# A change to a kernel

A Trainium2 kernel in Tile. Each change is traced through the code before it is run; then its result is given, and at the end why.

## The inputs

From the reference program:

~~~python
D_MODEL = 1024
BATCH = 1
SEQ = 2048
DEPTH = 1
CHUNK = 64
Q_BLOCK = 128
MEM_LEN = 256
EPS = 1e-6
MLA_HEADS = 4
MLA_Q_RANK = 256
MLA_KV_RANK = 128
MLA_NOPE = 64
MLA_ROPE = 32
MLA_V = 128
ROPE_THETA = 10000.0
FOX_HEADS = 4
FOX_DIM = 64
CHK_HEADS = 4
CHK_DIM = 64
CHK_LEFT = 8
BAND = (CHK_LEFT + 1) * CHUNK
REL_MAX = 128
REL_SIZE = (CHUNK - 1) + REL_MAX + 1
A_WIDTH = MLA_HEADS * MLA_V
B_WIDTH = FOX_HEADS * FOX_DIM
C_WIDTH = CHK_HEADS * CHK_DIM
MIX_WIDTH = A_WIDTH + B_WIDTH + C_WIDTH
IN_SIZES = (MLA_Q_RANK, MLA_KV_RANK, MLA_ROPE,
            B_WIDTH, B_WIDTH, B_WIDTH, FOX_HEADS,
            C_WIDTH, C_WIDTH, C_WIDTH)
IN_WIDTH = sum(IN_SIZES)
IN_SPLIT_POINTS = tuple(int(v) for v in np.cumsum(IN_SIZES)[:-1])
CROSS_HEADS = 4
CROSS_DIM = 128
CROSS_WIDTH = CROSS_HEADS * CROSS_DIM
FFN_HIDDEN = ((-(-(8 * D_MODEL) // 3) + 255) // 256) * 256
kernel_name = 'hybrid_mla_fox_chunkrel_block'
_drawn_inputs = setup_inputs
def setup_inputs(seed: int = 0) -> dict:
    key = jax.random.key(seed)
    ks = jax.random.split(key, 24)
    def nrm(k, shape, fan_in):
        return jax.random.normal(k, shape, jnp.float32) * (fan_in ** -0.5)
    def gain(k, shape):
        return 1.0 + 0.05 * jax.random.normal(k, shape, jnp.float32)
    L = DEPTH
    return {
        'x': jax.random.normal(ks[0], (BATCH, SEQ, D_MODEL), jnp.float32),
        'mem': jax.random.normal(ks[1], (BATCH, MEM_LEN, D_MODEL), jnp.float32),
        'norm_mix': gain(ks[2], (L, D_MODEL)),
        'w_in': nrm(ks[3], (L, D_MODEL, IN_WIDTH), D_MODEL),
        'q_norm': gain(ks[4], (L, MLA_Q_RANK)),
        'w_uq': nrm(ks[5], (L, MLA_Q_RANK, MLA_HEADS * (MLA_NOPE + MLA_ROPE)), MLA_Q_RANK),
        'kv_norm': gain(ks[6], (L, MLA_KV_RANK)),
        'w_ukv': nrm(ks[7], (L, MLA_KV_RANK, MLA_HEADS * (MLA_NOPE + MLA_V)), MLA_KV_RANK),
        'f_bias': jax.random.uniform(ks[8], (L, FOX_HEADS), jnp.float32, minval=1.0, maxval=4.0),
        'rel_bias': 0.3 * jax.random.normal(ks[9], (L, CHK_HEADS, REL_SIZE), jnp.float32),
        'out_norm': gain(ks[10], (L, MIX_WIDTH)),
        'w_o': nrm(ks[11], (L, MIX_WIDTH, D_MODEL), MIX_WIDTH),
        'norm_cross': gain(ks[12], (L, D_MODEL)),
        'norm_mem': gain(ks[13], (L, D_MODEL)),
        'w_cq': nrm(ks[14], (L, D_MODEL, CROSS_WIDTH), D_MODEL),
        'w_ckv': nrm(ks[15], (L, D_MODEL, 2 * CROSS_WIDTH), D_MODEL),
        'w_co': nrm(ks[16], (L, CROSS_WIDTH, D_MODEL), CROSS_WIDTH),
        'norm_ffn': gain(ks[17], (L, D_MODEL)),
        'w_gu': nrm(ks[18], (L, D_MODEL, 2 * FFN_HIDDEN), D_MODEL),
        'w_down': nrm(ks[19], (L, FFN_HIDDEN, D_MODEL), FFN_HIDDEN),
        'final_norm': gain(ks[20], (D_MODEL,)),
    }
def setup_inputs(seed=0):
    import zlib
    import numpy as np
    out = dict(_drawn_inputs(seed))
    spreads = {}
    factors = {'norm_cross': 8.0, 'norm_mem': 8.0, 'norm_ffn': 8.0}
    for name, (base, spread) in spreads.items():
        noise = np.random.default_rng([zlib.crc32(name.encode()), seed]).standard_normal(out[name].shape)
        drawn = base * np.exp(spread * noise) if base else spread * noise
        out[name] = jnp.asarray(drawn.astype(out[name].dtype))
    for name, factor in factors.items():
        out[name] = (out[name] * factor).astype(out[name].dtype)
    return out
~~~

## The kernel

This version passes the check below. Parts that the changes do not touch are left out, as marked.

~~~python
from contextlib import ExitStack
import concourse.bass as bass
import concourse.tile as tile
from concourse import mybir
from concourse.masks import make_identity
from concourse._compat import with_exitstack
F32 = mybir.dt.float32
F32R = mybir.dt.float32r
BF16 = mybir.dt.bfloat16
AF = mybir.ActivationFunctionType
ALU = mybir.AluOpType
PSUM = bass.MemoryType.PSUM
P = 128
S = 2048
D = 1024
KT = D // P
MEM = 256
EPS = 1e-6
NCH = 4
CH = 512
HALF = 1024
FF = 2816
NF = FF // P
BIG = 1.0e30
MLA_SCALE = 96.0 ** -0.5
CROSS_SCALE = 128.0 ** -0.5
@with_exitstack
def kernel_body(ctx: ExitStack, tc: tile.TileContext, a: dict, out: bass.AP, dbg=None):
    nc = tc.nc
    dbg = dbg or {}
    def f32(ap):
        return ap.bitcast(F32)
    def pool(es, name, **k):
        return es.enter_context(tc.tile_pool(name=name, bufs=1, reuse_waits="tile", **k))
    def scratch(shape, name):
        if name in dbg:
            return dbg[name]
        return tc.dram_tile(shape, F32, name=name)
    s_mqn = [[scratch([2, P, CH], f"s_mqn{m}_{c}") for c in range(NCH)] for m in range(2)]
    s_mqr = [scratch([2, P, CH], f"s_mqr{c}") for c in range(NCH)]
    s_mk = [[scratch([2, P, CH], f"s_mk{m}_{c}") for c in range(NCH)] for m in range(2)]
    s_kpe = [scratch([2, 32, CH], f"s_kpe{c}") for c in range(NCH)]
    s_mv = [scratch([2, CH, 512], f"s_mv{c}") for c in range(NCH)]
    s_qk = [[scratch([2, P, CH], f"s_qk{m}_{c}") for c in range(NCH)] for m in range(8)]
    s_fcv = [scratch([CH, 8, P], f"s_fcv{c}") for c in range(NCH)]
    s_cum = scratch([2, 2, 4, 16, P], "s_cum")
    s_ck = scratch([2, P, 4, MEM], "s_ck")
    s_cv = scratch([2, P, 2, 512], "s_cv")
    s_y = [scratch([CH, D], f"s_y{c}") for c in range(NCH)]
    s_x2 = [scratch([CH, D], f"s_x2_{c}") for c in range(NCH)]
# ... lines 51 to 57 stand in the diff
    ident = const.tile([P, P], F32, name="ident")
    make_identity(nc, ident)
    mask_d = const.tile([P, CH], F32, name="mask_d")
    nc.gpsimd.memset(mask_d, 0.0)
    nc.gpsimd.affine_select(out=mask_d[:, CH - P:CH], in_=mask_d[:, CH - P:CH], pattern=[[-1, P]],
                            compare_op=ALU.is_ge, fill=BIG, base=0, channel_multiplier=1)
    gains = const.tile([P, 48], F32, name="gains")
    G_MIX, G_OUT, G_CROSS, G_MEM, G_Q, G_KV = 0, 8, 16, 24, 32, 34
    lf = const.tile([P, 16, 4], F32, name="lf")
    s_mask = scratch([8, CH], "s_mask")
    nc.scalar.dma_start(gains[:, 0:35], a["gains"])
    def mm3(ps, pairs, start=True, stop=True):
        seq = []
        for (lh, ll), (rh, rl) in pairs:
            seq += [(lh, rh), (lh, rl), (ll, rh)]
        n = len(seq)
        for i, (l, r) in enumerate(seq):
            nc.tensor.matmul(ps, l, r, start=start and i == 0, stop=stop and i == n - 1)
    epsc = const.tile([P, 1], F32, name="epsc")
    nc.vector.memset(epsc, EPS)
    def rms_newton(ss, sizes):
        n = len(sizes)
        rs = sp.tile([P, 4], F32, name="rms_rs", tag="rms_rs", bufs=4)
        nt = sp.tile([P, 4], F32, name="rms_nt", tag="rms_nt", bufs=4)
        runs = [(0, n)] if len(set(sizes)) == 1 else [(i, i + 1) for i in range(n)]
        for i, j in runs:
            nc.scalar.activation(rs[:, i:j], ss[:, i:j], AF.Ln, bias=epsc, scale=1.0 / sizes[i])
            nc.vector.tensor_scalar(out=nt[:, i:j], in0=ss[:, i:j], scalar1=-0.5 / sizes[i], scalar2=-0.5 * EPS,
                                    op0=ALU.mult, op1=ALU.add)
        nc.scalar.activation(rs[:, 0:n], rs[:, 0:n], AF.Exp, scale=-0.5)
        nc.vector.tensor_mul(nt[:, 0:n], nt[:, 0:n], rs[:, 0:n])
        nc.vector.tensor_mul(nt[:, 0:n], nt[:, 0:n], rs[:, 0:n])
        nc.vector.tensor_scalar(out=nt[:, 0:n], in0=nt[:, 0:n], scalar1=1.5, scalar2=None, op0=ALU.add)
        return rs, nt
    def rms_scale(src, segs, junk, small):
        ss = small.tile([P, 4], F32, name="rms_ss", tag="rms_ss", bufs=4)
        for i, (lo, hi) in enumerate(segs):
            nc.scalar.activation(junk[:, lo:hi], src[:, lo:hi], AF.Square, accum_out=ss[:, i:i + 1])
        return rms_newton(ss, [hi - lo for lo, hi in segs])
    def rms_rows(src, segs, dst, small, junk=None):
        rs, nt = rms_scale(src, segs, dst if junk is None else junk, small)
        for i, (lo, hi) in enumerate(segs):
            nc.vector.tensor_scalar(out=dst[:, lo:hi], in0=src[:, lo:hi], scalar1=rs[:, i:i + 1],
                                    scalar2=nt[:, i:i + 1], op0=ALU.mult, op1=ALU.mult)
    def transpose_split(hts, goff, hpool, ppool, tag, bufs, ptag="tp", pbufs=2):
# ... lines 103 to 106 left out
    def transpose_steps(hts, goff, hpool, ppool, tag, bufs, ptag="tp", pbufs=2):
        hs, ls = [], []
        n = len(hts) * P
        def one(kt):
            ps = ppool.tile([P, CH], F32, name="tr_ps", tag=ptag, bufs=pbufs)
            for t, ht in enumerate(hts):
# ... lines 113 to 116 left out
            nc.scalar.mul(th, ps[:, 0:n], g)
            nc.vector.scalar_tensor_tensor(out=tl, in0=ps[:, 0:n], scalar=g, in1=f32(th),
                                           op0=ALU.mult, op1=ALU.subtract)
            hs.append(th)
            ls.append(tl)
        return [lambda kt=kt: one(kt) for kt in range(KT)], (hs, ls)
    def split(raw, hi, lo):
        nc.vector.tensor_copy(hi, raw)
        nc.gpsimd.tensor_sub(lo, raw, f32(hi))
    def split_ps(ps, hi, lo):
        nc.scalar.copy(hi, ps)
        nc.vector.tensor_sub(lo, ps, f32(hi))
    with ExitStack() as es:
        xp = pool(es, "p1x")
        op = pool(es, "p1o")
        hp = pool(es, "p1h")
        wp = pool(es, "p1w")
        stp = pool(es, "p1st")
        pp = pool(es, "p1p", space=PSUM)
        BLK = [420, 512, 512, 512]
        def load_wk(b, k, home=None):
            if home:
                wh, wl = home
            else:
                wh = wp.tile([P, 512], F32R, name=f"wh{b}", tag="wh", bufs=11)
                wl = wp.tile([P, 512], F32R, name=f"wl{b}", tag="wl", bufs=11)
            wr = wp.tile([P, 512], F32, name=f"wr{b}", tag="wr", bufs=4)
# ... lines 144 to 147 left out
            nc.vector.tensor_copy(wh[:, 0:o], wr[:, 0:o])
            eng = nc.gpsimd if k % 2 else nc.vector
            eng.tensor_sub(wl[:, 0:o], wr[:, 0:o], f32(wh[:, 0:o]))
            return wh, wl
        def load_block(b):
            return [load_wk(b, k) for k in range(KT)]
        def load_x(c, src=None, n=CH, goff=G_MIX):
            hs, ls = [], []
            def one(k):
                r = xp.tile([P, CH], F32, name="xr", tag="xr", bufs=3)
                nc.sync.dma_start(r[:, 0:n], (a["xT"] if src is None else src)[k * P:(k + 1) * P, c * CH:c * CH + n])
# ... lines 159 to 161 left out
                nc.scalar.mul(th, r[:, 0:n], g)
                nc.vector.scalar_tensor_tensor(out=tl, in0=r[:, 0:n], scalar=g, in1=f32(th), op0=ALU.mult,
                                               op1=ALU.subtract)
                hs.append(th)
                ls.append(tl)
            return [lambda k=k: one(k) for k in range(KT)], (hs, ls)
        rcol = [sp.tile([P, 4], F32, name=f"rcol{i}") for i in range(5)]
# ... lines 169 to 171 left out
        def stats(c, src=None, n=4):
            ss = sp.tile([P, 4], F32, name="ss", tag="rms_ss", bufs=4)
            for t in range(n):
                ht = xp.tile([P, D], F32, name="ht", tag="ht", bufs=2)
                r0 = c * CH + t * P if src is None else t * P
                nc.sync.dma_start(ht, (a["x"][0] if src is None else src)[r0:r0 + P, :])
                nc.scalar.activation(ht, ht, AF.Square, accum_out=ss[:, t:t + 1])
            rs, nt = rms_newton(ss, [D] * n)
            nc.vector.tensor_mul(rcol[c][:, 0:n], rs[:, 0:n], nt[:, 0:n])
            dg[c] = op.tile([P, 4, P], F32, name="dg", tag="dg", bufs=1)
            for t in range(n):
                nc.vector.tensor_scalar(out=dg[c][:, t, :], in0=ident, scalar1=rcol[c][:, t:t + 1], scalar2=None,
                                        op0=ALU.mult)
        def spread_rows(c, n=4):
            ps = pp.tile([P, CH], F32, name="rb", tag="tp", bufs=2)
# ... lines 187 to 189 left out
            nc.scalar.copy(rb[:, 0:n * P], ps[:, 0:n * P])
            return rb
        def mla_weights():
            r1 = xp.tile([P, 2, 4, P], F32, name="r1", tag="ht", bufs=2)
# ... lines 194 to 197 left out
            r2 = xp.tile([P, 768], F32, name="r2", tag="ht", bufs=2)
# ... lines 199 to 210 left out
        def round_masks():
            mr = xp.tile([8, 2, CH], F32, name="mr", tag="ht", bufs=2)
# ... lines 213 to 218 left out
        def store2(dst, sh, sl, rows=P, eng=None):
            for i, x in enumerate((sh, sl)):
                (eng or nc.sync).dma_start(dst[i], f32(x[0:rows, :]))
        def block0(c, hT, w):
            hh, hl = hT
# ... lines 224 to 226 left out
            def pair(k, t):
                ts = slice(t * P, (t + 1) * P)
                return (hh[k][:, ts], hl[k][:, ts]), (w[k][0][:, 0:n], w[k][1][:, 0:n])
            def tile_(t):
                ps = pp.tile([P, CH], F32, name="mm", tag="mm", bufs=3)
                mm3(ps[:, 0:n], [pair(k, t) for k in range(KT)])
                finish(t, ps)
            def first():
                ps = [pp.tile([P, CH], F32, name="mm", tag="mm", bufs=3) for _ in range(3)]
                ps.append(pp.tile([P, CH], F32, name="m2", tag="m2", bufs=3))
                for k in range(KT):
                    for t in range(4):
                        mm3(ps[t][:, 0:n], [pair(k, t)], start=k == 0, stop=k == KT - 1)
                for t in range(4):
                    finish(t, ps[t])
            def finish(t, ps):
                ck = op.tile([P, 420], F32, name="ck", tag="ck", bufs=2)
                nc.scalar.mul(ck, ps[:, 0:n], rcol[c][:, t:t + 1])
                cq = op.tile([P, 384], F32, name="cq", tag="cq", bufs=4)
                rms_rows(ck, [(0, 256), (256, 384)], cq, sp)
                nc.gpsimd.tensor_copy(kr[:, t, :], ck[:, 384:416])
                nc.gpsimd.tensor_copy(lf[:, c * 4 + t, :], ck[:, 416:420])
                cn.append(cq)
            return ([lambda t=t: tile_(t) for t in range(4)] if c else [first]), (kr, cn)
        def mla(c, kr, cn, mw):
# ... lines 252 to 258 left out
            def rope_k():
                t1 = op.tile([P, 4, 16], F32, name="t1", tag="t1", bufs=2)
                t2 = op.tile([P, 4, 16], F32, name="t2", tag="t2", bufs=2)
                x1, x2 = kr[:, :, 0:16], kr[:, :, 16:32]
                nc.gpsimd.tensor_mul(t1, x1, cosk)
                nc.gpsimd.tensor_mul(t2, x2, sink)
                nc.gpsimd.tensor_sub(kp[:, :, 0:16], t1, t2)
                t3 = op.tile([P, 4, 16], F32, name="t3", tag="t1", bufs=2)
                t4 = op.tile([P, 4, 16], F32, name="t4", tag="t2", bufs=2)
                nc.gpsimd.tensor_mul(t3, x1, sink)
                nc.gpsimd.tensor_mul(t4, x2, cosk)
                nc.gpsimd.tensor_add(kp[:, :, 16:32], t3, t4)
            def turn_c(j):
                ps = pp.tile([P, CH], F32, name="cTp", tag="tp", bufs=2)
# ... lines 273 to 277 left out
                nc.scalar.mul(th, ps, g)
                nc.vector.scalar_tensor_tensor(out=tl, in0=ps, scalar=g, in1=f32(th), op0=ALU.mult, op1=ALU.subtract)
                cT.append((th, tl))
            def turn_k():
                ps = pp.tile([P, CH], F32, name="kpT", tag="tp", bufs=2)
# ... lines 283 to 287 left out
            def queries(m):
                ps = pp.tile([P, CH], F32, name="m2", tag="m2", bufs=3)
                mm3(ps, [((uqh[:, k, m, :], uql[:, k, m, :]), cT[k]) for k in range(2)])
# ... lines 291 to 294 left out
            def rope_q():
                for m in range(2):
                    ps = pp.tile([P, CH], F32, name="m2", tag="m2", bufs=3)
                    mm3(ps, [((uqh[:, k, 2 + m, :], uql[:, k, 2 + m, :]), cT[k]) for k in range(2)])
                    r = op.tile([P, CH], F32, name="r", tag=f"r{m}", bufs=1)
                    nc.vector.tensor_mul(r, ps, tab[:, m, :])
                    rr.append(r)
                nc.vector.tensor_add(rr[0], rr[0], rr[1])
            def rope_q2():
                sh, sl = stage("st")
                nc.scalar.copy(sh, rr[0])
                nc.gpsimd.tensor_sub(sl, rr[0], f32(sh))
                store2(s_mqr[c], sh, sl)
            def keys(m):
                ps = pp.tile([P, CH], F32, name="m2", tag="m2", bufs=3)
                mm3(ps, [((ukh[:, m * P:(m + 1) * P], ukl[:, m * P:(m + 1) * P]), cT[2])])
# ... lines 311 to 313 left out
            def vals(t):
                ts = slice(t * P, (t + 1) * P)
                ps = pp.tile([P, CH], F32, name="m2", tag="m2", bufs=3)
                mm3(ps, [((cT[2][0][:, ts], cT[2][1][:, ts]), (ukh[:, 256:768], ukl[:, 256:768]))])
# ... lines 318 to 324 left out
        def block1(c, hT, w, t):
            hh, hl = hT
            ts = slice(t * P, (t + 1) * P)
            ps = pp.tile([P, CH], F32, name="mm", tag="mm", bufs=3)
            mm3(ps, [((hh[k][:, ts], hl[k][:, ts]), w[k]) for k in range(KT)])
# ... lines 330 to 332 left out
            nc.scalar.mul(sv[:, :, 0:64], psv, rc)
            nc.vector.scalar_tensor_tensor(out=sv[:, :, 64:128], in0=psv, scalar=rc, in1=f32(sv[:, :, 0:64]),
                                           op0=ALU.mult, op1=ALU.subtract)
            nc.sync.dma_start(s_fcv[c][t * P:(t + 1) * P, :, :], f32(sv))
        kept = []
        def keep(*store):
            kept.append(store)
            if len(kept) > 1:
                store2(*kept.pop(0), eng=nc.scalar)
        def block23(b, c, hT, w, last=False):
            hh, hl = hT
            def tile_(m):
                ms = slice(m * P, (m + 1) * P)
                ps = pp.tile([P, CH], F32, name="mm", tag="mm", bufs=3)
                mm3(ps, [((w[k][0][:, ms], w[k][1][:, ms]), (hh[k], hl[k])) for k in range(KT)])
                sh, sl = stage("st")
                r = stp.tile([P, CH], F32, name="r", tag="rq", bufs=1)
                nc.vector.scalar_tensor_tensor(out=r, in0=ps, scalar=-0.125 if m < 2 else 1.0, in1=rb[c], op0=ALU.mult,
                                               op1=ALU.mult)
                nc.scalar.copy(sh, r)
                nc.gpsimd.tensor_sub(sl, r, f32(sh))
                (keep if last else store2)(s_qk[(b - 2) * 4 + m][c], sh, sl)
            return [lambda m=m: tile_(m) for m in range(4)]
        def forget():
            fp = op
            fb = fp.tile([P, 4], F32, name="fb")
            nc.scalar.dma_start(fb, a["f_bias"].partition_broadcast(P).rearrange("p o f -> p (o f)"))
# ... lines 360 to 363 left out
            nc.vector.tensor_scalar(out=u, in0=z, scalar1=-1.0, scalar2=None, op0=ALU.mult)
            nc.vector.tensor_tensor(out=v, in0=z, in1=u, op=ALU.min)
            nc.scalar.activation(e, v, AF.Exp)
            nc.vector.tensor_scalar(out=u, in0=e, scalar1=1.0, scalar2=None, op0=ALU.add)
            nc.vector.tensor_scalar(out=v, in0=u, scalar1=-1.0, scalar2=None, op0=ALU.add)
            nc.vector.tensor_sub(v, e, v)
            nc.scalar.activation(e, u, AF.Ln)
            nc.vector.reciprocal(u, u)
# ... lines 372 to 380 left out
            p1 = pp.tile([P, CH], F32, name="fg1", tag="m2", bufs=3)
            nc.tensor.matmul(p1[:, 0:64], tri, zf, start=True, stop=True)
            p2 = pp.tile([P, CH], F32, name="fg2", tag="m2", bufs=3)
# ... lines 384 to 418 left out
        for half in range(2):
# ... lines 420 to 450 left out
        hh, hl = hm
        rm = spread_rows(4, 2)
        for t in range(2):
            ts = slice(t * P, (t + 1) * P)
# ... lines 455 to 472 left out
    with ExitStack() as es:
# ... lines 474 to 478 left out
        pp = pool(es, "app", space=PSUM)
# ... lines 480 to 539 left out
        BT = {}
# ... lines 541 to 549 left out
        def scores(u):
# ... lines 551 to 556 left out
            def plan(t):
# ... lines 558 to 563 left out
                def piece(done, n, first):
# ... lines 565 to 574 left out
                    while b < n:
# ... lines 576 to 580 left out
                        dst = ps[:, b * P:(b + run) * P]
                        if kind == "M":
                            rows = 100 if c == g else 96
                            seq = [(u.qa[0:rows, qs], kk[0][0:rows, ks]), (u.qa[0:96, qs], kk[1][0:96, ks]),
                                   (u.qb[0:96, qs], kk[0][0:96, ks])]
                        else:
                            seq = [(u.qa[:, qs], kk[0][:, ks]), (u.qb[:, qs], kk[1][:, ks])]
# ... lines 588 to 591 left out
                    dst = v.pt[:, done * P:done * P + w]
# ... lines 593 to 599 left out
                    else:
                        b0 = (k0 - (i - 4) + done) * P
                        add = mask_d[:, CH - w:CH] if kind == "F" else BT[h][:, b0:b0 + w]
# ... lines 603 to 606 left out
                def exp():
                    nc.scalar.activation(v.pt[:, 0:nk * P], v.pt[:, 0:nk * P], AF.Exp, bias=v.prev, scale=-1.0,
                                         accum_out=u.l[:, t:t + 1])
# ... lines 610 to 622 left out
        cnt = [0]
        def values(u):
# ... lines 625 to 635 left out
            def tr(b):
                t0, t1 = cover(b)
                ps = pp.tile([P, CH], F32, name="tp", tag="tp", bufs=4)
# ... lines 639 to 641 left out
                hi = ptp.tile([P, CH], F32R, name="pth", tag="pth", bufs=6)
                lo = ptp.tile([P, CH], F32R, name="ptl", tag="ptl", bufs=6)
                cs = slice(t0 * P, t1 * P)
# ... lines 645 to 654 left out
            def pv(b):
                hi, lo, cs = pts.pop(b)
                kv = KV[kind, h, b // 4]
                vs = slice((b % 4) * P, (b % 4 + 1) * P)
                if b == blocks[0]:
                    st.ps = pp.tile([P, CH], F32, name="pv", tag="pv", bufs=1)
                if kind == "M":
                    seq = [(kv[2][:, vs], hi), (kv[3][:, vs], hi), (kv[2][:, vs], lo)]
                else:
                    seq = [(kv[2][:, vs], hi), (kv[2][:, vs], lo)]
                for j, (l, r) in enumerate(seq):
                    nc.tensor.matmul(st.ps[:, cs], l, r[:, cs], start=b == blocks[0] and j == 0,
                                     stop=b == blocks[-1] and j == len(seq) - 1)
            def fin():
                u.osb = ptp.tile([P, CH], F32, name="osb", tag="osb", bufs=2)
                nc.scalar.copy(u.osb, st.ps)
            def out():
                rl = sp.tile([P, 4], F32, name="rl", tag="rl", bufs=4)
                nc.vector.reciprocal(rl, u.l)
                ps = pp.tile([P, CH], F32, name="tp", tag="tp", bufs=4)
# ... lines 675 to 682 left out
                else:
                    ys = ptp.tile([P, 4, n], F32, name="ys", tag="ys", bufs=1)
                    nc.scalar.copy(ys, o[:, :, 0:64])
# ... lines 686 to 690 left out
            for b in blocks:
                def f(b=b):
                    tr(b)
                    pend.append(lambda: pv(b))
                    if b == blocks[-1]:
                        pend.append(fin)
# ... lines 697 to 700 left out
                steps.append(((t1 - t0) * (1 + (3 if kind == "M" else 2) / 4), f))
# ... lines 702 to 711 left out
        held = [("M", 3, 3)]
        order = [o for o in order if o not in held] + held
        def pre(n):
# ... lines 715 to 719 left out
            units.append(prep(kind, h, g))
# ... lines 721 to 725 left out
        for _, s in scores(units[0]):
            s()
        bias_tab(0)
        def spread(steps):
            tot = sum(c for c, _ in steps) or 1
            r, acc = [], 0
            for c, f in steps:
                r.append(((acc + c / 2) / tot, f))
                acc += c
            return r
        for n in range(len(order)):
            if n + AHEAD < len(order):
                pre(n + AHEAD)
            A = scores(units[n + 1]) if n + 1 < len(order) else []
            B = values(units[n])
            seq = [(x, 0, f) for x, f in spread(A)] + [(x, 1, f) for x, f in spread(B)]
            for _, _, f in sorted(seq, key=lambda z: z[:2]):
# ... lines 743 to 752 left out
    with ExitStack() as es:
        xp = pool(es, "ox")
        wp = pool(es, "ow")
        hp = pool(es, "oh")
        rp = pool(es, "or")
        pp = pool(es, "opp", space=PSUM)
        def loadw(src, tag, bufs, k):
            n = src.shape[1]
            th = wp.tile([P, n], F32R, name="wh_", tag=tag + "h", bufs=bufs)
            tl = wp.tile([P, n], F32R, name="wl_", tag=tag + "l", bufs=bufs)
            r = wp.tile([P, n], F32, name="wraw", tag="wraw", bufs=2)
# ... lines 764 to 767 left out
        def load_wq(k):
            th, tl = wqp.tile([P, 512], F32R, name=f"wqh{k}"), wqp.tile([P, 512], F32R, name=f"wql{k}")
            r = wp.tile([P, 512], F32, name="wraw", tag="wraw", bufs=2)
# ... lines 771 to 773 left out
        def load_y(c):
            hts = []
            for t in range(2):
                yt = xp.tile([P, D], F32, name="yt", tag="yt", bufs=3)
                nc.scalar.dma_start(yt, s_y[c // 2][(c % 2) * 256 + t * P:(c % 2) * 256 + (t + 1) * P, :])
                ht = xp.tile([P, D], F32, name="yht", tag="ht", bufs=4)
                rms_rows(yt, [(0, 512), (512, 768), (768, 1024)], ht, sp)
                hts.append(ht)
            return transpose_split(hts, G_OUT, hp, pp, "yT", 16, pbufs=2)
# ... lines 783 to 786 left out
        for c in range(8):
            hh, hl = yT.pop(c)
# ... lines 789 to 796 left out
            for t in range(2):
                ts = slice(t * P, (t + 1) * P)
                r0 = c * 256 + t * P
                rr = slice(r0 % CH, r0 % CH + P)
                xt = rp.tile([P, D], F32, name="xt", tag="xt", bufs=3)
                nc.sync.dma_start(xt, a["x"][0][r0:r0 + P, :])
                for n in range(2):
                    ns = slice(n * 512, (n + 1) * 512)
                    ps = pp.tile([P, CH], F32, name="mm", tag="mm", bufs=6)
                    mm3(ps, [((hh[k][:, ts], hl[k][:, ts]), (wo[k][0][:, ns], wo[k][1][:, ns])) for k in range(KT)])
                    nc.vector.tensor_add(xt[:, ns], ps, xt[:, ns])
                nc.scalar.dma_start(s_x2[c // 2][rr, :], xt)
                ht = rp.tile([P, D], F32, name="xh", tag="xh", bufs=2)
                rms_rows(xt, [(0, D)], ht, sp)
                nc.sync.dma_start(s_h2[c // 2][rr, :], ht)
    with ExitStack() as es:
        xp = pool(es, "cx")
        hp = pool(es, "ch")
        ap_ = pool(es, "ca")
        rp = pool(es, "cr")
        wp = pool(es, "cw")
        pp = pool(es, "cpp", space=PSUM)
        def load_x2(c):
            hts = []
            for t in range(4):
                ht = xp.tile([P, D], F32, name="ht", tag="ht", bufs=4)
                nc.sync.dma_start(ht, s_h2[c][t * P:(t + 1) * P, :])
                hts.append(ht)
            return hts
        def turn(hts):
            return transpose_split(hts, G_CROSS, hp, pp, "xT", 8)
        def cq(h, xT):
            hs = slice(h * P, (h + 1) * P)
            ps = pp.tile([P, CH], F32, name="cq", tag="q", bufs=1)
            mm3(ps, [((wq[k][0][:, hs], wq[k][1][:, hs]), (xT[0][k], xT[1][k])) for k in range(KT)])
# ... lines 832 to 835 left out
        def soft(h, q):
            qh, ql = q
            pt = ap_.tile([P, 4, MEM], F32, name="cp", tag="cp", bufs=2)
            m = sp.tile([P, 4], F32, name="cm", tag="cm", bufs=2)
            l = sp.tile([P, 4], F32, name="cl", tag="cl", bufs=2)
            for t in range(4):
                ts = slice(t * P, (t + 1) * P)
                if t % 2 == 0:
                    ps = pp.tile([P, 2, MEM], F32, name="cs", tag="s", bufs=2)
                mm3(ps[:, t % 2, :], [((qh[:, ts], ql[:, ts]), (mkT[0][:, h, :], mkT[1][:, h, :]))])
                nc.vector.tensor_scalar(out=pt[:, t, :], in0=ps[:, t % 2, :], scalar1=-CROSS_SCALE, scalar2=None,
                                        op0=ALU.mult, op1=ALU.min, accum_out=m[:, t:t + 1])
                nc.scalar.activation(pt[:, t, :], pt[:, t, :], AF.Exp, bias=m[:, t:t + 1], scale=-1.0,
                                     accum_out=l[:, t:t + 1])
            nc.vector.reciprocal(l, l)
# ... lines 851 to 853 left out
        def val(h, pt):
            hs = slice(h * P, (h + 1) * P)
            pts = []
            for b in range(2):
                ps = pp.tile([P, CH], F32, name="ctp", tag="tp", bufs=2)
# ... lines 859 to 863 left out
                pts.append((ph, pl))
            ps = pp.tile([P, CH], F32, name="cpv", tag="pv", bufs=1)
            mm3(ps, [((mv[0][:, b, hs], mv[1][:, b, hs]), pts[b]) for b in range(2)])
# ... lines 867 to 870 left out
        def outp(c, oT, t):
            ts = slice(t * P, (t + 1) * P)
            xt = rp.tile([P, D], F32, name="x3", tag="x3", bufs=3)
            nc.sync.dma_start(xt, s_x2[c][t * P:(t + 1) * P, :])
            for n in range(2):
                ns = slice(n * 512, (n + 1) * 512)
                ps = pp.tile([P, CH], F32, name="co", tag="o", bufs=2)
                mm3(ps, [((oT[h][0][:, ts], oT[h][1][:, ts]), (wc[h][0][:, ns], wc[h][1][:, ns])) for h in range(4)])
                nc.vector.tensor_add(xt[:, ns], ps, xt[:, ns])
            nc.sync.dma_start(s_x3[c][t * P:(t + 1) * P, :], xt)
            ht = rp.tile([P, D], F32, name="xh", tag="xh", bufs=2)
            rs, nt = rms_scale(xt, [(0, D)], ht, sp)
            nc.vector.tensor_mul(rs[:, 0:1], rs[:, 0:1], nt[:, 0:1])
            nc.vector.scalar_tensor_tensor(out=ht, in0=xt, scalar=rs[:, 0:1], in1=hgain, op0=ALU.mult, op1=ALU.mult)
            nc.sync.dma_start(s_h3[c][t * P:(t + 1) * P, :], ht)
        xT = turn(load_x2(0))
        hgain = wp.tile([P, D], F32, name="hgain")
        nc.sync.dma_start(hgain, a["norm_ffn"].rearrange("o d -> (o d)").partition_broadcast(P))
        wc = []
        for k in range(4):
            r = rp.tile([P, D], F32, name="wraw", tag="x3", bufs=3)
            nc.sync.dma_start(r, a["w_co"][0][k * P:(k + 1) * P, :])
            wc.append((wp.tile([P, D], F32R, name=f"wch{k}"), wp.tile([P, D], F32R, name=f"wcl{k}")))
# ... lines 894 to 896 left out
        for c in range(NCH):
            if c + 1 < NCH:
# ... lines 899 to 901 left out
            for h in range(4):
                nq = cq(h + 1, xT) if h < 3 else None
                npt = soft(h, q)
                if pt is not None:
                    oT.append(val(h - 1, pt))
                if prev is not None:
# ... lines 908 to 910 left out
            if c + 1 < NCH:
                xT = turn(hts)
                q = cq(0, xT)
            oT.append(val(3, pt))
# ... lines 915 to 918 left out
    with ExitStack() as es:
        xp = pool(es, "fx")
        hp = pool(es, "fh")
        gp = pool(es, "fg", side="right")
        wp = pool(es, "fw", side="right")
        hp2 = pool(es, "fh2")
        pp = pool(es, "fpp", space=PSUM)
        w_gu = a["w_gu"][0].rearrange("(k p) n -> p k n", p=P)
        def load_h(c):
            hts = []
            for t in range(4):
                ht = xp.tile([P, D], F32, name="ht", tag="ht", bufs=8)
                nc.sync.dma_start(ht, s_h3[c][t * P:(t + 1) * P, :])
                hts.append(ht)
            return hts
        gp.tile([P, 24], F32, name="pad")
        def bt(n, j):
            hb = hp if n in ("11", "21") else hp2
            return tuple(hb.tile([P, CH], F32R, name=f"b{n}_{j}{x}", tag=f"b{n}_{j}{x}", bufs=1) for x in "hl")
        def split2(raw, tiles, k):
            nc.scalar.copy(tiles[0], raw)
            (nc.gpsimd if k else nc.vector).tensor_sub(tiles[1], raw, f32(tiles[0]))
        def tmp(name, tag=None):
            return gp.tile([P, CH], F32, name=name, tag=tag or name, bufs=1)
        def blocks(h1, h2):
            B = {}
            lo, hi = slice(0, 512), slice(512, 1024)
            t3 = []
            for t in range(4):
                x = xp.tile([P, 512], F32, name="t3", tag="t3", bufs=4)
                nc.gpsimd.tensor_sub(x, h2[t][:, hi], h2[t][:, lo])
                t3.append(x)
            for t in range(4):
                nc.gpsimd.tensor_sub(h2[t][:, lo], h2[t][:, lo], h1[t][:, lo])
            def turn(n, rows):
                B[n] = [bt(n, j) for j in range(4)]
                for j in range(4):
                    ps = pp.tile([P, CH], F32, name="tp", tag="tp", bufs=2)
                    for t in range(4):
                        nc.tensor.transpose(ps[:, t * P:(t + 1) * P], rows[t][:, j * P:(j + 1) * P], ident)
                    nc.scalar.copy(B[n][j][0], ps)
                    nc.vector.tensor_sub(B[n][j][1], ps, f32(B[n][j][0]))
            def after1():
                turn("11", [h[:, lo] for h in h1])
                for t in range(4):
                    nc.gpsimd.tensor_add(h1[t][:, lo], h1[t][:, lo], t3[t])
            def after2():
                turn("21", [h[:, hi] for h in h1])
                for t in range(4):
                    nc.gpsimd.tensor_sub(h1[t][:, hi], h1[t][:, hi], h1[t][:, lo])
            return B, {"p1": after1, "p5": lambda: turn("t1", [h[:, lo] for h in h2]), "p2": after2,
                       "p6": lambda: turn("t2", [h[:, lo] for h in h1]), "p7": lambda: turn("t3", t3),
                       "p3": lambda: turn("22", [h[:, hi] for h in h2]),
                       "p4": lambda: turn("t4", [h[:, hi] for h in h1])}
        def prep_w(f):
            r = []
            for o in (0, FF):
                x = wp.tile([P, 2, CH], F32, name="graw", tag="graw", bufs=3)
                nc.sync.dma_start(x.rearrange("p i (k n) -> p (i k) n", n=P), w_gu[:, :, o + f * P:o + (f + 1) * P])
                r.append(x)
            a11, a12, a21, a22 = r[0][:, 0, :], r[0][:, 1, :], r[1][:, 0, :], r[1][:, 1, :]
            def ws(name):
                return wp.tile([P, CH], F32, name=name, tag=name, bufs=1)
            s1, s2, s3, s4 = ws("s1"), ws("s2"), ws("s3"), ws("s4")
            nc.vector.tensor_add(s1, a21, a22)
            nc.vector.tensor_sub(s2, s1, a11)
            nc.vector.tensor_sub(s3, a11, a21)
# ... lines 986 to 999 stand in the diff
            block(ps, a11, B["11"])
            after.get("p1", lambda: None)()
            p1 = tmp("p1")
            nc.scalar.copy(p1, ps)
            ps = acc("p5")
            block(ps, s1, B["t1"])
            after.get("p5", lambda: None)()
            z5 = tmp("z5")
            nc.scalar.copy(z5, ps)
# ... lines 1009 to 1015 stand in the diff
            block(ps, s2, B["t2"])
# ... lines 1017 to 1023 stand in the diff
            after.get("p7", lambda: None)()
            nc.vector.tensor_add(u2, ps, u2)
            nc.gpsimd.tensor_add(z5, z5, u2)
            ps = acc("p3")
            block(ps, s4, B["22"])
            after.get("p3", lambda: None)()
# ... lines 1030 to 1042 stand in the diff
        for half in range(2):
            for f in range(NF):
                after = {}
                if f == NF - 3 and half == 0:
                    nB, nafter = blocks(load_h(2), load_h(3))
                if f == NF - 1 and half == 0:
                    after = nafter
                gated(half, f, B, after)
            B = nB
    with ExitStack() as es:
        rp = pool(es, "dr")
        wp = pool(es, "dw")
# ... lines 1055 to 1130 stand in the diff
    arrays = {n: np.ascontiguousarray(inputs[n]) for n in _INS}
    u = np.arange(768)
    idx = np.clip(639 - u, -63, 128) + 63
    arrays["rel_ext"] = np.ascontiguousarray(np.tile(np.asarray(inputs["rel_bias"])[0][:, idx], (1, P)))
    arrays["gains"] = np.ascontiguousarray(np.concatenate(
        [np.asarray(inputs[n])[0].reshape(-1, P) for n in ("norm_mix", "out_norm", "norm_cross", "norm_mem", "q_norm",
                                                           "kv_norm")]).T)
    arrays["xT"] = np.ascontiguousarray(np.asarray(inputs["x"])[0].T)
    arrays["memT"] = np.ascontiguousarray(np.asarray(inputs["mem"])[0].T)
    w = np.asarray(inputs["w_in"])[0]
    arrays["w_in"] = np.ascontiguousarray(np.concatenate(
        [w[:, i:j] for i, j in ((0, 416), (1184, 1188), (928, 1184), (1700, 1956), (416, 928), (1188, 1700))], axis=1))
    w = np.asarray(inputs["w_uq"])[0].reshape(256, 4, 96)
    arrays["w_uq"] = np.ascontiguousarray(np.concatenate(
        [w[:, :, 0:64].reshape(256, 256), w[:, :, 64:96].reshape(256, P),
         np.concatenate([w[:, :, 80:96], w[:, :, 64:80]], axis=2).reshape(256, P)], axis=1))
    w = np.asarray(inputs["w_ukv"])[0].reshape(P, 4, 192)
    arrays["w_ukv"] = np.ascontiguousarray(np.concatenate(
        [w[:, :, 0:64].reshape(P, 256), w[:, :, 64:192].reshape(P, 512)], axis=1))
    mask = np.zeros((8, CH), np.float32)
    for r in range(4):
        mask[r, r * P:r * P + 64] = 1.0
        mask[4 + r, r * P + 64:r * P + 128] = -BIG
    arrays["mask_rows"] = mask
    pos = np.arange(S, dtype=np.float32)
# ... lines 1156 to 1164 left out
def kernel(**inputs):
# ... lines 1166 to 1172 left out
    o = nc.dram_tensor("out_0_dram", (1, S, D), F32, kind="ExternalOutput").ap()
# ... lines 1174 to 1177 left out
~~~

## The check

Each version is built for the chip and then run in the instruction-level simulator with its race detector on. The run must end, and the outputs must be finite and agree with the reference within bounds. A version can fail by a data race, a semaphore race, a deadlock, NaN or inf, wrong values, a read of memory that it has not written, or a refusal by the build. The simulator fills memory that was never written with NaN and refuses most reads of bytes that still belong to an earlier tile. Tile gives a tile its slot at its first write; tiles of one tag take their slots in the order in which the code first writes them, while other ready work may be reordered; a deadlock over slots is found when the kernel is built.

## Change 1, to the kernel above

~~~diff
--- before.py
+++ after.py
@@ -51,7 +51,7 @@
     s_x3 = [scratch([CH, D], f"s_x3_{c}") for c in range(NCH)]
     s_h2 = [scratch([CH, D], f"s_h2_{c}") for c in range(NCH)]
     s_h3 = [scratch([CH, D], f"s_h3_{c}") for c in range(NCH)]
-    s_g = [[scratch([P, HALF], f"s_g{i}_{f}") for f in range(NF)] for i in range(2)]
+    s_g = [[[scratch([P, CH], f"s_g{i}_{j}_{x}") for x in range(7)] for j in range(NF // 2)] for i in range(2)]
     nc.scalar.preload_act_table_set("natural_log_exp_and_others")
     const = pool(ctx, "const")
     sp = pool(ctx, "small")
@@ -986,14 +986,16 @@
             nc.vector.tensor_sub(s4, a12, s2)
             res = []
             for i, x in enumerate((a11, s1, a12, s2, s3, s4, a22)):
-                t = tuple(wp.tile([P, CH], F32R, name="aw" + y, tag="aw" + y, bufs=5) for y in "hl")
+                t = tuple(wp.tile([P, CH], F32R, name="aw" + y, tag="aw" + y, bufs=4) for y in "hl")
                 split2(x, t, i % 3)
                 res.append(t)
             return res
         def block(ps, w, b):
             mm3(ps, [((w[0][:, j * P:(j + 1) * P], w[1][:, j * P:(j + 1) * P]), b[j]) for j in range(4)])
+        even = {}
         def gated(half, f, B, after):
             a11, s1, a12, s2, s3, s4, a22 = prep_w(f)
+            pair = gp.tile([P, 2, CH], F32, name="pair", bufs=1) if f % 2 == 0 else None
             def acc(name):
                 return pp.tile([P, CH], F32, name=name, tag="g", bufs=6)
             ps = acc("p1")
@@ -1009,7 +1011,7 @@
             ps = acc("p2")
             block(ps, a12, B["21"])
             after.get("p2", lambda: None)()
-            g1 = tmp("g1")
+            g1 = tmp("g1") if pair is None else pair[:, 0, :]
             nc.vector.tensor_add(g1, ps, p1)
             nc.scalar.activation(g1, g1, AF.Silu)
             ps = acc("p6")
@@ -1017,7 +1019,7 @@
             after.get("p6", lambda: None)()
             u2 = tmp("u2")
             nc.vector.tensor_add(u2, ps, p1)
-            u4 = tmp("u4")
+            u4 = tmp("u4") if pair is None else pair[:, 1, :]
             nc.gpsimd.tensor_add(u4, u2, z5)
             ps = acc("p7")
             block(ps, s3, B["t3"])
@@ -1030,13 +1032,23 @@
             nc.vector.tensor_add(u4, ps, u4)
             nc.scalar.activation(u4, u4, AF.Silu)
             nc.gpsimd.tensor_mul(u4, u4, z5)
-            nc.sync.dma_start(s_g[half][f][:, CH:2 * CH], u4)
             ps = acc("p4")
             block(ps, a22, B["t4"])
             after.get("p4", lambda: None)()
             nc.vector.tensor_add(u2, ps, u2)
             nc.vector.tensor_mul(g1, g1, u2)
-            nc.sync.dma_start(s_g[half][f][:, 0:CH], g1)
+            dst = s_g[half][f // 2]
+            if pair is not None:
+                even[0] = g1, u4
+                nc.sync.dma_start(dst[0], g1)
+                return
+            a11, a21 = even[0]
+            nc.gpsimd.tensor_add(z5, a21, u4)
+            nc.gpsimd.tensor_sub(a21, a11, a21)
+            nc.gpsimd.tensor_sub(u2, u4, a21)
+            nc.gpsimd.tensor_sub(a11, g1, u2)
+            for d, x in zip(dst[1:], (g1, u4, z5, u2, a21, a11)):
+                nc.sync.dma_start(d, x)
         B, stages = blocks(load_h(0), load_h(1))
         for st in stages.values():
             st()
@@ -1055,76 +1067,97 @@
         gp = pool(es, "dg")
         xp = pool(es, "dx")
         pp = pool(es, "dpp", space=PSUM)
-        GRP = 2
         fgain = xp.tile([P, D], F32, name="fgain")
         acc = [xp.tile([P, D], F32, name=f"acc{t}") for t in range(16)]
-        def load_f(f):
-            g = rp.tile([P, S], F32, name="graw", tag="graw", bufs=2)
-            for i in range(2):
-                nc.sync.dma_start(g[:, i * HALF:(i + 1) * HALF], s_g[i][f])
-            w = rp.tile([P, D], F32, name="draw", tag="draw", bufs=2)
-            nc.sync.dma_start(w, a["w_down"][0][f * P:(f + 1) * P, :])
-            return g, w
-        def split_w(w, eng):
-            wh = wp.tile([P, D], F32R, name="wdh", tag="wdh", bufs=4)
-            wl = wp.tile([P, D], F32R, name="wdl", tag="wdl", bufs=4)
-            nc.vector.tensor_copy(wh, w)
-            eng.tensor_sub(wl, w, f32(wh))
-            return wh, wl
-        def split_c(g, c, eng):
-            cs = slice(c * CH, (c + 1) * CH)
-            gh = gp.tile([P, CH], F32R, name="gh", tag="gh", bufs=14)
-            gl = gp.tile([P, CH], F32R, name="gl", tag="gl", bufs=14)
-            nc.scalar.copy(gh, g[:, cs])
-            eng.tensor_sub(gl, g[:, cs], f32(gh))
-            return gh, gl
-        for f0 in range(0, NF, GRP):
-            raw = [load_f(f) for f in range(f0, f0 + GRP)]
-            engs = (nc.vector, nc.gpsimd) if f0 == 0 else (nc.gpsimd, nc.gpsimd)
-            ws = [split_w(w, engs[0]) for _, w in raw]
-            gs = [[] for _ in raw]
-            for c in range(NCH):
-                for i, (g, _) in enumerate(raw):
-                    gs[i].append(split_c(g, c, engs[i % 2]))
-            ops = list(zip(gs, ws))
-            if f0 == 0:
-                for t in range(16):
-                    nc.scalar.dma_start(acc[t], s_x3[t // 4][(t % 4) * P:(t % 4 + 1) * P, :])
-                nc.sync.dma_start(fgain, a["final_norm"].partition_broadcast(P))
-            for t in range(16):
-                ts = slice((t % 4) * P, (t % 4 + 1) * P)
-                last = f0 + GRP == NF
-                if last:
-                    ss = sp.tile([P, 2], F32, name="ss", tag="ss", bufs=4)
-                    junk = xp.tile([P, 512], BF16, name="junk", tag="junk", bufs=2)
-                for n in range(2):
-                    ns = slice(n * 512, (n + 1) * 512)
-                    ps = pp.tile([P, CH], F32, name="dn", tag="dn", bufs=8)
-                    mm3(ps, [((g[t // 4][0][:, ts], g[t // 4][1][:, ts]), (w[0][:, ns], w[1][:, ns])) for g, w in ops])
-                    nc.vector.tensor_add(acc[t][:, ns], ps, acc[t][:, ns])
-                    if last:
-                        nc.scalar.activation(junk, acc[t][:, ns], AF.Square, accum_out=ss[:, n:n + 1])
-                if last:
-                    v = sp.tile([P, 1], F32, name="v", tag="v", bufs=4)
-                    rs = sp.tile([P, 1], F32, name="rs", tag="rs", bufs=4)
-                    nt = sp.tile([P, 1], F32, name="nt", tag="nt", bufs=4)
-                    nc.vector.tensor_add(v, ss[:, 0:1], ss[:, 1:2])
-                    nc.scalar.activation(rs, v, AF.Sqrt, bias=epsc, scale=1.0 / D)
-                    nc.vector.tensor_scalar(out=v, in0=v, scalar1=-0.5 / D, scalar2=-0.5 * EPS, op0=ALU.mult,
-                                            op1=ALU.add)
-                    nc.vector.reciprocal(rs, rs)
-                    nc.vector.tensor_scalar(out=nt, in0=rs, scalar1=rs, scalar2=v, op0=ALU.mult, op1=ALU.mult)
-                    nc.vector.tensor_scalar(out=rs, in0=nt, scalar1=1.5, scalar2=rs, op0=ALU.add, op1=ALU.mult)
-                    ot = xp.tile([P, D], F32, name="ot", tag="ot", bufs=3)
-                    for n in range(2):
-                        ns = slice(n * 512, (n + 1) * 512)
-                        if n == 0 and t < 15:
-                            nc.scalar.mul(ot[:, ns], acc[t][:, ns], rs)
-                            nc.gpsimd.tensor_mul(ot[:, ns], ot[:, ns], fgain[:, ns])
-                        else:
-                            nc.vector.scalar_tensor_tensor(out=ot[:, ns], in0=acc[t][:, ns], scalar=rs,
-                                                           in1=fgain[:, ns], op0=ALU.mult, op1=ALU.mult)
-                        nc.sync.dma_start(out[t * P:(t + 1) * P, ns], ot[:, ns])
+        lo, hi = slice(0, 512), slice(512, 1024)
+        cnt = [0]
+        def parts(x, p, name, bufs):
+            t = tuple(p.tile([P, CH], F32R, name=name + y, tag=name + y, bufs=bufs) for y in "hl")
+            nc.scalar.copy(t[0], x)
+            cnt[0] += 1
+            (nc.vector if cnt[0] % 3 == 0 else nc.gpsimd).tensor_sub(t[1], x, f32(t[0]))
+            return t
+        def weights(js):
+            raw = []
+            for j in js:
+                w = [rp.tile([P, D], F32, name="draw", tag="draw", bufs=4) for _ in range(2)]
+                for i in range(2):
+                    f = 2 * j + i
+                    nc.sync.dma_start(w[i], a["w_down"][0][f * P:(f + 1) * P, :])
+                b11, b12, b21, b22 = w[0][:, lo], w[0][:, hi], w[1][:, lo], w[1][:, hi]
+                t3 = rp.tile([P, CH], F32, name="t3", tag="t3", bufs=2)
+                t2 = rp.tile([P, CH], F32, name="t2", tag="t2", bufs=2)
+                nc.gpsimd.tensor_sub(t3, b22, b12)
+                nc.gpsimd.tensor_sub(b12, b12, b11)
+                nc.gpsimd.tensor_sub(t2, b22, b12)
+                raw.append({1: b11, 6: t2, 7: t3, 5: b12, 3: b22, 2: b21})
+            r = {p: [parts(x[p], wp, "wd", 14) for x in raw] for p in (1, 6, 7, 5, 3, 2)}
+            for x in raw:
+                nc.gpsimd.tensor_sub(x[6], x[2], x[6])
+            r[4] = [parts(x[6], wp, "wd", 14) for x in raw]
+            return r
+        ROWS = {1: 0, 2: 1, 4: 2, 5: 3, 6: 4, 7: 5, 3: 6}
+        def tokens(half, js, p):
+            r = []
+            for j in js:
+                x = rp.tile([P, CH], F32, name="graw", tag="graw", bufs=3)
+                nc.sync.dma_start(x, s_g[half][j][ROWS[p]])
+                r.append(parts(x, gp, "gd", 10))
+            return r
+        def finish(t):
+            ss = sp.tile([P, 2], F32, name="ss", tag="ss", bufs=4)
+            for n in range(2):
+                ns = slice(n * 512, (n + 1) * 512)
+                junk = xp.tile([P, 512], BF16, name="junk", tag="junk", bufs=1)
+                nc.scalar.activation(junk, acc[t][:, ns], AF.Square, accum_out=ss[:, n:n + 1])
+            v = sp.tile([P, 1], F32, name="v", tag="v", bufs=4)
+            rs = sp.tile([P, 1], F32, name="rs", tag="rs", bufs=4)
+            nt = sp.tile([P, 1], F32, name="nt", tag="nt", bufs=4)
+            nc.vector.tensor_add(v, ss[:, 0:1], ss[:, 1:2])
+            nc.scalar.activation(rs, v, AF.Sqrt, bias=epsc, scale=1.0 / D)
+            nc.vector.tensor_scalar(out=v, in0=v, scalar1=-0.5 / D, scalar2=-0.5 * EPS, op0=ALU.mult, op1=ALU.add)
+            nc.vector.reciprocal(rs, rs)
+            nc.vector.tensor_scalar(out=nt, in0=rs, scalar1=rs, scalar2=v, op0=ALU.mult, op1=ALU.mult)
+            nc.vector.tensor_scalar(out=rs, in0=nt, scalar1=1.5, scalar2=rs, op0=ALU.add, op1=ALU.mult)
+            ot = xp.tile([P, D], F32, name="ot", tag="ot", bufs=2)
+            for n in range(2):
+                ns = slice(n * 512, (n + 1) * 512)
+                if n == 0 and t < 15:
+                    nc.scalar.mul(ot[:, ns], acc[t][:, ns], rs)
+                    nc.gpsimd.tensor_mul(ot[:, ns], ot[:, ns], fgain[:, ns])
+                else:
+                    nc.vector.scalar_tensor_tensor(out=ot[:, ns], in0=acc[t][:, ns], scalar=rs, in1=fgain[:, ns],
+                                                   op0=ALU.mult, op1=ALU.mult)
+                nc.sync.dma_start(out[t * P:(t + 1) * P, ns], ot[:, ns])
+        CHAINS = [[(1, ["11"]), (6, ["12"]), (7, ["21", "22"])], [(5, ["22"]), (3, ["12"])], [(2, ["11"])], [(4, ["21"])]]
+        groups = [[0]] + [[j, j + 1] for j in range(1, NF // 2, 2)]
+        for js in groups:
+            last = js is groups[-1]
+            ws = weights(js)
+            for half in range(2):
+                for chain in CHAINS:
+                    gs = {p: tokens(half, js, p) for p, _ in chain}
+                    if js is groups[0] and half == 0 and chain is CHAINS[0]:
+                        for t in range(16):
+                            nc.scalar.dma_start(acc[t], s_x3[t // 4][(t % 4) * P:(t % 4 + 1) * P, :])
+                        nc.sync.dma_start(fgain, a["final_norm"].partition_broadcast(P))
+                    ps = [pp.tile([P, CH], F32, name="dn", tag="dn", bufs=8) for _ in range(4)]
+                    for p, into in chain:
+                        for t in range(4):
+                            ts = slice(t * P, (t + 1) * P)
+                            seq = []
+                            for (gh, gl), (wh, wl) in zip(gs[p], ws[p]):
+                                seq += [(gh, wh), (gh, wl), (gl, wh)]
+                            for i, (l, r) in enumerate(seq):
+                                nc.tensor.matmul(ps[t], l[:, ts], r, start=p == chain[0][0] and i == 0,
+                                                 stop=i == len(seq) - 1, skip_group_check=True)
+                            for b in into:
+                                x = acc[(2 * half + int(b[0]) - 1) * 4 + t][:, hi if b[1] == "2" else lo]
+                                nc.vector.tensor_add(x, ps[t], x)
+                            if last and chain is CHAINS[2]:
+                                finish(2 * half * 4 + t)
+                            if last and chain is CHAINS[3]:
+                                finish((2 * half + 1) * 4 + t)
 _INS = ["x", "mem", "f_bias", "w_o", "w_cq", "w_ckv", "w_co", "norm_ffn", "w_gu", "w_down", "final_norm"]
 def _arrays(inputs):
     import numpy as np
~~~

### Trace

1. The hunks, in order.
- `s_g` becomes `[2][11][7]` DRAM tiles of `[P, CH]`.
- Tags `awh`/`awl` go from 5 to 4 slots; a `pair` tile `[P, 2, CH]`, one slot, is made at even `f`; an `even` dict is added.
- `g1` and `u4` live in `pair` at even `f`.
- The stores change: even `f` stores one tile; odd `f` forms four combinations and stores six.
- The down phase becomes seven products per pair of hidden blocks, with tags `draw` 4, `t2`/`t3` 2, `wdh`/`wdl` 14, `graw` 3, `gdh`/`gdl` 10, `dn` 8, `junk` 1, `ot` 2.

2. `s_g` indices. NF = 22, so `NF // 2` is 11, and `s_g[half][f // 2]` covers j = 0..10 with seven tiles each. The names `s_g{i}_{j}_{x}` are distinct. Even f writes `dst[0]`; odd f writes `dst[1:]`, six tiles from a six-element tuple. All seven are written before the down phase reads them. The old `[:, CH:2 * CH]` slice is gone from the writer.

3. Can four `aw` slots deadlock when `prep_w` writes seven tiles of each tag? Allocation order is a11, s1, a12, s2, s3, s4, a22. The blocks use them as p1 a11, p5 s1, p2 a12, p6 s2, p7 s3, p3 s4, p4 a22, the same order. The fifth tile, s3, needs the p1 block finished. That block needs only a11, `B["11"]` and a PSUM slot. The sixth needs p5, the seventh p2, and the next f's a11 needs p6. No block needs a later `aw` tile than its own, so no cycle forms. With f = 21 and half 0, each `after` follows its block, and `turn("11")` needs only the old "11" operands freed by that block.

4. `pair` lifetime. At f = 0 it is first written at `g1`/`u4`, then `even[0] = g1, u4` keeps the views. At f = 1 `pair` is None, so `g1` and `u4` are separate tmp tiles and nothing aliases. At f = 2 a new `pair` needs the old slot after the f = 1 stores of `a21` and `a11`. Those stores depend on nothing from f = 2. The last f of a half is 21, odd, so no half begins with a stale pair.

5. In-place arithmetic at odd f. Here `a11`, `a21` are the even block for the first and second 512 tokens; `g1`, `u4` are the odd block, A12 and A22.
- `z5` = A21 + A22 = S1. Its earlier reader, `tensor_mul(u4, u4, z5)`, is an earlier instruction and is ordered by Tile.
- `a21` = A11 − A21 = S3.
- `u2` = A22 − S3 = S2, after `tensor_mul(g1, g1, u2)` has read the old value.
- `a11` = A12 − S2 = S4, overwriting bytes that the even store `dma_start(dst[0], g1)` reads; the same tile view gives Tile a write-after-read edge.
All operands are SBUF, so GpSimd may take them; every byte was written first.

6. Is `ROWS` consistent? Stored rows are 0 A11, 1 A12, 2 A22, 3 S1, 4 S2, 5 S3, 6 S4. `ROWS` gives 1→0, 2→1, 4→2, 5→3, 6→4, 7→5, 3→6. Products are P1 = A11·B11, P2 = A12·B21, P3 = S4·B22, P4 = A22·T4, P5 = S1·T1, P6 = S2·T2, P7 = S3·T3.

7. Weights. `t3` = b22 − b12 is taken before b12 changes; `b12` becomes b12 − b11 = T1; `t2` = b22 − T1 = T2. Then x[6] = b21 − T2 after `parts` has read T2, so P4 uses the negated T4. Does the sign come out? C21 = P1+P6+P7 − A22·(T2−B21), which equals U3 plus this P4. The add in `tensor_add(x, ps[t], x)` is therefore right.

8. Chains. Chain 0 adds P1 to 11, then P1+P6 to 12, then P1+P6+P7 to 21 and 22. Chain 1 adds P5 to 22, then P5+P3 to 12. Chain 2 adds P2 to 11; chain 3 adds P4 to 21. The sums are C11 = P1+P2, C12 = P1+P6+P5+P3, C21 = U3+P4, C22 = U3+P5, all correct. The acc index `(2 * half + int(b[0]) - 1) * 4 + t` spans 0..15.

9. PSUM. The partial sum is read by VectorE after P1, and accumulation continues with `start=False`. Does the bank collide or lose its bits? Each `dn` tile is 512 fp32, one whole bank, so eight tiles fill eight banks. The Trainium skill, on PSUM, says bits stay set until the next `first_mm` in that bank × quadrant, that the last flag has no effect, and that a synchronised mid-group read is allowed. Tile orders P6's matmul behind the read. `skip_group_check=True` is passed on the matmuls of the reopened group; whether that keyword is accepted is not shown in printed passing lines.

10. Slot order in the down phase. `groups` is [0], [1,2], ..., [9,10]. Group 0 takes 7 of 14 `wd` slots. Group 1 takes the other 7, then reuses 7 released in order 1, 6, 7, 5, 3, 2, 4, the order of CHAINS. Each group of two takes 14. `gd`: chain 0 holds 6, chain 1 holds 4, total 10; all users of an earlier chain come earlier in code. `draw` holds 4 for two j, `t2` and `t3` hold 2 each. Raw `graw` tiles are released by their own `parts`. None needs a later release.

11. `finish`. In the last group, first-row blocks are complete after chain 2 (11 from 0 and 2; 12 from 0 and 1), and second-row blocks after chain 3. Indices are `8*half + t` and `8*half + 4 + t`, so all sixteen are finished once. `ss` columns 0 and 1 are both written before the add. `acc` and `fgain` are loaded before the first accumulate. The `junk` rewrite is an ordered WAW.

12. Space. Gated phase: `aw` loses 2 × 2048 bytes and `pair` adds 4096, net zero. Down phase per partition: `draw` 16384, `t2`+`t3` 8192, `graw` 6144, `wd` 57344, `gd` 40960, `fgain` 4096, `acc` 65536, `junk` 1024, `ot` 8192; total 207872. The skill's SBUF page gives about 208 KiB usable, leaving about 5,000. Visible const tiles are 512+2048+192+256+4, about 3040 with 32-byte padding. Visible `sp` tags at 32 bytes: rms 384, rcol 160, rl 128, cm and cl 128, ss/v/rs/nt 512, total 1312. That leaves about 600 bytes for `sp` tiles in left-out lines. The passing gated phase needs 202 KiB plus 96 bytes, which bounds const plus `sp` by about 5,900, not by about 5,000. The printed lines show a fit, narrowly.

13. Weighing. The algebra, slots and orders close. The riskiest new access is the continued accumulation into `ps[t]` after VectorE reads it; the tile dependency together with `start=p == chain[0][0] and i == 0` and `skip_group_check=True` closes it. The remaining risk is the narrow SBUF total, which would be a build refusal. The forecast is a pass.

Verdict before the run: it passes the check (chance of passing: 77 in 100).

### Result

The version passed the check. It also gave the right result on a Trainium2 chip.

## Why change 1 passed

A near version deadlocked:

~~~text
DeadlockException: Deadlock detected!
Tile x1_21037 (needed by I-21040, InstTensorTensor from kernel.py::1047) is waiting for a slot of tag 't3' of pool 'fx' (bufs=4); all of that tag's slots are held by t3_20876, t3_20878, t3_20880, t3_20882.
Tile pair_21090 (needed by I-21134, InstTensorTensor from kernel.py::1015) is waiting for a slot of tag 'pair' (without tag= or offset=, a tile's tag is its name) of pool 'fg' (bufs=1); all of that tag's slots are held by pair_20751.
[cut]
~~~

From that version to this one:

~~~diff
--- before.py
+++ after.py
@@ -1044,10 +1044,9 @@
                 return
             a11, a21 = even[0]
-            x1, x2, x4 = (xp.tile([P, CH], F32, name=n, tag="t3", bufs=4) for n in ("x1", "x2", "x4"))
-            nc.gpsimd.tensor_add(x1, a21, u4)
+            nc.gpsimd.tensor_add(z5, a21, u4)
             nc.gpsimd.tensor_sub(a21, a11, a21)
-            nc.gpsimd.tensor_sub(x2, x1, a11)
-            nc.gpsimd.tensor_sub(x4, g1, x2)
-            for d, x in zip(dst[1:], (g1, u4, x1, x2, a21, x4)):
+            nc.gpsimd.tensor_sub(u2, u4, a21)
+            nc.gpsimd.tensor_sub(a11, g1, u2)
+            for d, x in zip(dst[1:], (g1, u4, z5, u2, a21, a11)):
                 nc.sync.dma_start(d, x)
         B, stages = blocks(load_h(0), load_h(1))
~~~

The change could most easily have broken in the odd-`f` combinations, at f = 19 of half 0. `blocks(load_h(2), load_h(3))` runs there, before `gated`, and first writes all four `t3` tiles of pool `fx`. They are released only after the `after1` adds and `turn("t3", t3)`, which run inside `gated` at f = 21.

The near version took `x1`, `x2` and `x4` from that same tag (bufs=4). The message shows `x1_21037` waiting on the four `t3` tiles, and `pair_21090` waiting on `pair_20751`. By the code these are likely the pairs of f = 20 and f = 18. The old pair is read by the very combinations that wait for `x1`. Without a new pair, f = 20 stops at `nc.vector.tensor_add(g1, ps, p1)`, and f = 21 likely never reaches the releases. The message is cut, so that last link is read from the code.

Here `nc.gpsimd.tensor_add(z5, a21, u4)`, `tensor_sub(u2, u4, a21)` and `tensor_sub(a11, g1, u2)` write into tiles already held and no longer needed. No slot is requested, so the old pair is released by f = 19's own work. The algebra holds: A22 − S3 equals S1 − A11. The rule, from the message and code: a tile must not wait for a slot whose release depends on its own write or consumers.

The trace in hindsight. The forecast was right. 

Steps 4 and 5 decided it: the stores that free `pair` "depend on nothing from f = 2", and the combinations overwrite tiles already held. Step 4 ran only the first trips. The trip where the near version stopped, f = 19 with `blocks` called ahead of `gated`, was not traced, and step 13 named the PSUM accumulation as the riskiest access instead.

The result settles two open doubts: the `skip_group_check` keyword of step 9 is accepted, and the space of step 12, which rested on left-out lines, fits. The sums recount to 207872 bytes and about 600 left over for the `sp` tiles in left-out lines.

To carry over. When a change adds tiles to a tag that prefetched work also uses, find the trip where the prefetch holds every slot, and check that the release does not depend on work that waits for the new tile.
